# A change to a kernel

A Trainium2 kernel in raw Bass. Each change is traced through the code before it is run; then its result is given, and at the end why.

## The inputs

From the reference program:

~~~python
D_MODEL = 1024
BATCH = 1
SEQ = 512
DEPTH = 2
D_FF = 4 * D_MODEL
NORM_EPS = 1e-6
N_EVEN = (DEPTH + 1) // 2
N_ODD = DEPTH // 2
GDN_HEADS = 8
GDN_HEAD_DIM = 64
GDN_WIDTH = GDN_HEADS * GDN_HEAD_DIM
GDN_CONV = 4
GDN_CHUNK = 64
SC_WIDTH = D_MODEL - GDN_WIDTH
SC_CONV = 3
EVEN_IN = 4 * GDN_WIDTH + 2 * GDN_HEADS + 3 * SC_WIDTH
NSA_HEADS = 16
NSA_HEAD_DIM = D_MODEL // NSA_HEADS
NSA_KV_GROUPS = 4
NSA_HPG = NSA_HEADS // NSA_KV_GROUPS
NSA_KV_WIDTH = NSA_KV_GROUPS * NSA_HEAD_DIM
CMP_BLOCK = 32
CMP_STRIDE = 16
CMP_HIDDEN = 256
SEL_BLOCK = 64
N_SELECT = 16
WINDOW = 512
Q_BLOCK = 128
ODD_IN = NSA_HEADS * NSA_HEAD_DIM + 6 * NSA_KV_WIDTH + 3 * NSA_HEADS
ROPE_THETA = 500000.0
ROPE_DIM = NSA_HEAD_DIM // 4
N_HEADS = D_MODEL // 128
QK_NOPE_DIM = 64
QK_ROPE_DIM = 32
QK_HEAD_DIM = QK_NOPE_DIM + QK_ROPE_DIM
V_HEAD_DIM = 64
ATTN_WIDTH = N_HEADS * V_HEAD_DIM
Q_LORA_RANK = D_MODEL // 4
KV_LORA_RANK = D_MODEL // 4
ROPE_THETA_2 = 10000.0
N_BRANCHES = 2
def setup_inputs(seed=0):
    out = dict(first_inputs(seed))
    for name, value in second_inputs(seed + 1).items():
        if name != "x":
            out[name + "_2"] = value
    return out
def setup_inputs(seed=0):
    import zlib
    import numpy as np
    out = dict(_drawn_inputs(seed))
    spreads = {}
    factors = {'mix_norm': 4.146,
     'mlp_norm': 5.125,
     'final_norm': 5.281,
     'ev_o_norm': 8.0,
     'od_cmp_pos': 3.553,
     'norm_g_2': 4.035,
     'q_latent_g_2': 8.0,
     'kv_latent_g_2': 8.0,
     'w_uq_2': 3.502,
     'q_head_g_2': 8.0,
     'k_head_g_2': 8.0,
     'b_merge_2': 7.545}
    for name, (base, spread) in spreads.items():
        noise = np.random.default_rng([zlib.crc32(name.encode()), seed]).standard_normal(out[name].shape)
        drawn = base * np.exp(spread * noise) if base else spread * noise
        out[name] = jnp.asarray(drawn.astype(out[name].dtype))
    for name, factor in factors.items():
        out[name] = (out[name] * factor).astype(out[name].dtype)
    return out
~~~

## The kernel

This version passes the check below. Parts that the changes do not touch are left out, as marked.

~~~python
import numpy as np
from concourse import mybir
F32 = mybir.dt.float32
F32R = mybir.dt.float32r
BF16 = mybir.dt.bfloat16
ACT = mybir.ActivationFunctionType
ALU = mybir.AluOpType
AX = mybir.AxisListType.X
P = 128
T = 512
D = 1024
KT = D // P
NT = T // P
FF_PARTS = 4
RING = 3
TILES = 8
GEMM_BANKS = 4
EPS = 1e-6
GDN_H, GDN_D = 8, 64
NSA_H, NSA_D, NSA_G = 16, 64, 4
N_CMP = T // 16
KC_ROW = (T + 16) // 2
MLA_H, MLA_QK, MLA_NOPE, MLA_ROPE = 8, 96, 64, 32
FG = 4
ROPE_SWAP = np.roll(np.arange(MLA_ROPE), MLA_ROPE // 2)
LAYERS2 = 2
NEG = -1e30
NSA_HEADS = [4 * (2 * (j // 4) + s) + j % 4 for j in range(8) for s in range(2)]
def columns(widths):
    at, out = 0, {}
    for name, width in widths:
        out[name] = (at, width)
        at += width
    return out, at
COMMON, COMMON_N = columns([("ident", P), ("ones", P)])
# ... lines 36 to 38 left out
PHASE_N = max(PHASE0_N, PHASE1_N, PHASE2_N)
PARAMS, PARAMS_N = columns([
# ... lines 41 to 85 left out
def stream_of(inp):
    blocks = []
    def pad(w, cols):
        return np.pad(w, ((0, 0), (0, cols - w.shape[1])))
    def add(tiles):
        tiles = list(tiles)
        assert len(tiles) % TILES == 0
        for n in range(0, len(tiles), TILES):
            blocks.append(np.concatenate(tiles[n:n + TILES], 1))
    def out_major(w):
        return [w[k:k + P, m:m + P] for m in range(0, w.shape[1], P) for k in range(0, w.shape[0], P)]
    def in_major(w):
        return [w[k:k + P, m:m + P] for k in range(0, w.shape[0], P) for m in range(0, w.shape[1], P)]
    def mlp(layer):
        up, down = inp["w_up"][layer], inp["w_down"][layer]
        for q in range(FF_PARTS):
            add(out_major(up[:, q * D:(q + 1) * D]))
            add(out_major(down[q * D:(q + 1) * D]))
# ... lines 104 to 108 left out
    for m in range(4):
        for first in (2064 + 512, 2064 + 1024, 2064):
            add(out_major(w[:, first + m * P:first + (m + 1) * P]))
    w = inp["ev_w_out"][0]
    add(out_major(w[512:]))
# ... lines 114 to 125 left out
    ang = 2 * np.pi * (np.arange(T)[:, None] * np.arange(T)[None, :] % T) / T
    dft_t = [np.cos(ang).astype(np.float32), np.sin(ang).astype(np.float32)]
    for l in range(LAYERS2):
        w = inp["w_in_2"][l]
        cq, ckv, kpe, za, uf, zf, ga, gf = np.split(w, np.cumsum([256, 256, 32, 512, 512, 512, 1024]), axis=1)
        kpe = np.concatenate([np.zeros((D, MLA_NOPE), w.dtype), kpe, kpe[:, ROPE_SWAP]], 1)
        for part in (cq, ckv, kpe, uf):
            add(out_major(part))
        uq = inp["w_uq_2"][l].reshape(256, MLA_H, MLA_QK)
        add(out_major(np.concatenate([uq, uq[:, :, MLA_NOPE + ROPE_SWAP]], 2).reshape(256, MLA_H * P)))
        ukv = inp["w_ukv_2"][l].reshape(256, MLA_H, 2, 64)
        add(out_major(ukv[:, :, 0].reshape(256, 512)))
        add(in_major(ukv[:, :, 1].reshape(256, 512)))
        add(out_major(za))
        add(out_major(zf))
        add(b for k in range(NT) for part in dft_t for b in in_major(part[k * P:(k + 1) * P]))
        pa, pf = out_major(inp["w_attn_proj_2"][l]), out_major(inp["w_fourier_proj_2"][l])
        for m in range(KT):
            add(out_major(ga[:, m * P:(m + 1) * P]))
            add(out_major(gf[:, m * P:(m + 1) * P]))
            add(pa[4 * m:4 * m + 4] + pf[4 * m:4 * m + 4])
        add(out_major(inp["w_out_2"][l]))
    return np.ascontiguousarray(np.stack(blocks))
def parameter_array(inp):
    out = np.zeros((P, PARAMS_N), np.float32)
    def put(name, a, n=0):
        at = PARAMS[name][0] + n
        out[:a.shape[0], at:at + a.shape[1]] = a
    def tiles(v):
        return v.reshape(-1, P).T
    out[:, PARAMS["eps"][0]] = EPS
    for l in range(2):
        put("mix_norm", tiles(inp["mix_norm"][l]), l * KT)
        put("mlp_norm", tiles(inp["mlp_norm"][l]), l * KT)
    put("final_norm", tiles(inp["final_norm"]))
    put("conv", inp["ev_qkv_conv"][0].reshape(4, 12, P).transpose(2, 1, 0).reshape(P, 48))
    put("sc_conv", inp["ev_sc_conv"][0].reshape(3, 4, P).transpose(2, 1, 0).reshape(P, 12))
    put("o_norm", np.tile(inp["ev_o_norm"][0], 2)[:, None])
    put("a_log", inp["ev_a_log"][0][:, None])
    put("dt_bias", inp["ev_dt_bias"][0][:, None])
    put("cmp_pos", inp["od_cmp_pos"][0].reshape(16, P).T)
    for k in range(2):
        put("cmp_k_w2", np.tile(inp["od_cmp_k_w2"][0][k * P:(k + 1) * P], (1, 2)), k * P)
        put("cmp_v_w2", inp["od_cmp_v_w2"][0][k * P:(k + 1) * P], k * NSA_D)
    for l in range(LAYERS2):
        put("norm2", tiles(inp["norm_g_2"][l]), l * KT)
        put("q_latent", tiles(inp["q_latent_g_2"][l]), l * 2)
        put("kv_latent", tiles(inp["kv_latent_g_2"][l]), l * 2)
        for name in ("q_head", "k_head"):
            gain = inp[name + "_g_2"][l]
            put(name, np.concatenate([gain, gain[MLA_NOPE + ROPE_SWAP]])[:, None], l)
        for branch in range(2):
            put("merge", tiles(inp["b_merge_2"][l, branch]), (l * 2 + branch) * KT)
    return out
L2_ORDER = [4, 5, 6, 7, 0, 1, 2, 3]
BESIDE = {2: [("gT",)], 3: [("gc",)], 4: [("gl",)], 5: [("gcr",)], **{6 + p: [("bb", p)] for p in range(4)}, 10: []}
for n, i in enumerate(L2_ORDER):
    BESIDE[3 + n] = BESIDE[3 + n] + [("l2", i)]
BESIDE_V = [[("pcT", n) for n in range(NT) if k == (0, 1, 3, 5)[n]] + [("rope", k)] for k in range(KT)]
ROPE_KEYS = {0: (8, 9), 2: (10, 11)}
SCAN_OUT = [(0,), (1, 2), (3, 4), (5,), (6, 7)]
DECAYED = ("gcb", "qk", "kk")
NORMS = [0, 1, 2, 3, "final", 4, 5]
def plan_core():
    block, bank, split = {}, {}, {}
    uses, fills, turn, at = [0] * 8, [0] * 8, [0, 0], 0
    def use(key, pool):
        b = pool * GEMM_BANKS + turn[pool] % 4
        turn[pool] += 1
        take(key, b, key[0] in DECAYED + ("kt", "vt") or pool == 1 and key[0] not in ("l2", "on", "lat", "hs2"))
    def take(key, b, announced=True):
        bank[key] = (b, uses[b], fills[b])
        uses[b] += 1
        fills[b] += announced
    def gemm(keys, blocks):
        nonlocal at
        for key in keys:
            block[key] = (at, at + blocks - 1)
            use(key, 0)
        at += blocks
    def scratch(*key):
        use(key, 1)
    def splits(*keys):
        for key in keys:
            split[key] = len(split)
    def norm(n):
        scratch("ssq", n)
        if n != "final":
            splits(*[("h", n, k) for k in range(KT)])
    def each(name, *rest, n):
        for m in range(n):
            gemm([(name, *rest, m)], 1)
    def mlp(layer):
        norm(2 * layer + 1)
        for q in range(FF_PARTS):
            each("up", layer, q, n=KT)
            splits(*[("a", layer, q, m) for m in range(KT)])
            each("down", layer, q, n=KT)
    norm(0)
    gemm([("ab",)], 1)
    each("qkv", n=12)
    each("z", n=4)
    for i in range(4):
        for name in ("cg", "hs", "bg"):
            gemm([(name, i)], 1)
        splits(("yb", i))
    for t in range(12):
        for key in BESIDE.get(t, ()):
            scratch(*key)
    for name in DECAYED:
        for s in range(2):
            use((name, s), 0)
    for p in range(4):
        for level in range(7):
            for name in (("y", "dx") if level else ("xt",)):
                for s in range(2):
                    scratch(name, 2 * p + s, level)
            if p == 0 and 1 <= level <= NT:
                use(("kt", level - 1), 0)
                use(("vt", level - 1), 0)
            if p < 3 and 1 <= level <= 2:
# ... lines 247 to 261 left out
    for m in range(0, KT, 2):
        gemm([("outb", m), ("outb", m + 1)], 1)
    for p in range(4):
        scratch("on", p)
    splits(*[("ya", p) for p in range(4)])
    for m in range(0, KT, 2):
        gemm([("out", 0, m), ("out", 0, m + 1)], 1)
# ... lines 269 to 340 left out
def halves(a, level, odd):
    return a.rearrange("p (g two e) -> p two g e", two=2, e=2 ** level)[:, odd]
def grouped(a, level):
    return a.rearrange("p (g e) -> p g e", e=2 ** level)
class Core:
    pass
def place(nc, c):
    at = (nc.sbuf_base + 63) // 64 * 64
    top = nc.sbuf_usable_end
    def put(name, shape, offset, dtype=F32):
        size = (4 * int(np.prod(shape[1:])) + 31) // 32 * 32
        assert offset + size <= top, (name, offset + size - top)
        return nc.alloc_sbuf_tensor_at(name, shape, dtype, offset=offset), offset + size
# ... lines 354 to 394 left out
    c.tok, o = put("tok", [P, 8, 32], o)
    c.S, o = put("S", [P, 4, GDN_D], o)
    MT_0, o = put("MT_0", [P, 2, T], o)
    c.notyet16, o = put("notyet16", [P, P], o, BF16)
# ... lines 399 to 457 left out
def add_semaphores(nc, ctx, c):
    def sem(name):
        return ctx.enter_context(nc.semaphore(name))
# ... lines 461 to 472 left out
    c.block_used = sem("block_used")
    c.split_src = sem("split_src")
    c.split_hi = sem("split_hi")
    c.split_lo = sem("split_lo")
# ... lines 477 to 523 left out
def program_tensor(pe, nc, c, block, bank, split):
# ... lines 525 to 527 left out
    def claim(key):
        b, n, _ = bank[key]
        if n:
            pe.wait_ge(c.bank_read[b], n)
        return c.psum[b]
    def fill(key):
        return c.bank_filled[bank[key][0]]
    def read(key):
        b, n, _ = bank[key]
        pe.wait_ge(c.bank_read[b], n + 1)
    def three(out, w_hi, w_lo, x_hi, x_lo, first, last):
        mm(out, w_hi, x_lo, start=first, stop=False)
        mm(out, w_lo, x_hi, start=False, stop=False)
        return mm(out, w_hi, x_hi, start=False, stop=last)
    def gemm(key, x_hi, x_lo, tile0=0, needs=None, cols=T, view=None):
        out = claim(key)[:, 0:cols]
        if view:
            out = view(out)
        for k in range(len(x_hi)):
            b, t = block[key][0] + (tile0 + k) // TILES, (tile0 + k) % TILES
            if k == 0 or t == 0:
                pe.wait_ge(c.w_lo_ready, b + 1)
            if needs:
                needs(k)
            w = slice(t * P, t * P + P)
            ins = three(out, c.w_hi[:, b % RING, w], c.w_lo[:, b % RING, w], x_hi[k], x_lo[k],
                        k == 0, k == len(x_hi) - 1)
            if t == TILES - 1:
                ins.then_inc(c.block_used, 1)
    def token_major(keys, x_hi, x_lo, n_in, needs=None, beside=None):
        outs = [claim(key) for key in keys]
        first, last = block[keys[0]]
        for k in range(n_in):
            b, half = first + k // 2, k % 2
            if half == 0:
                pe.wait_ge(c.w_lo_ready, b + 1)
# ... lines 564 to 574 left out
    def sum_squares(key, over, n=1, rows=P):
        out = claim(key)
        for k in range(n):
            i = sums[0]
            pe.wait_ge(c.sq_ready, i + 1)
            mm(out[0:rows, :], over, c.sq[0:rows, i % 2, :], start=k == 0, stop=k == n - 1).then_inc(c.sq_used, 1)
            sums[0] += 1
    def norm_sum(n):
        i = NORMS.index(n)
        out = claim(("ssq", n))
        pe.wait_ge(c.norm_sum, (i + 1) * (KT - 1))
        mm(out[:, :], ones, c.norm[:, i % 2, :], start=True, stop=True).then_inc(fill(("ssq", n)), 1)
    def tiles(t, n=KT, first=0):
        return [t[:, first + k, :] for k in range(n)]
    def parted(*key, first=0):
        return lambda k: pe.wait_ge(c.split_lo, split[(*key, first + k)] + 1)
    h_hi, h_lo = tiles(c.h_hi), tiles(c.h_lo)
    a_hi, a_lo = tiles(c.a_hi), tiles(c.a_lo)
    def mlp(layer):
        n = 2 * layer + 1
        for q in range(FF_PARTS):
            for m in range(KT):
                gemm(("up", layer, q, m), h_hi, h_lo, needs=parted("h", n) if q == m == 0 else None)
                if q == m == 0:
                    norm_sum(n)
            for m in range(KT):
                gemm(("down", layer, q, m), a_hi, a_lo, needs=parted("a", layer, q) if m == 0 else None)
# ... lines 602 to 658 left out
    for p in range(4):
# ... lines 660 to 666 left out
        for level in range(1, 6):
# ... lines 668 to 675 left out
            if p == 0 and level <= NT:
                ch = level - 1
                for name, first in (("kt", 4), ("vt", 8)):
                    out = claim((name, ch))
                    for n in range(4):
                        ins = nc.tensor.transpose(out[:, n * P:n * P + P], c.qkv[:, first + n, ch * P:ch * P + P], ident)
                    ins.then_inc(fill((name, ch)), 1)
            if p < 3:
# ... lines 684 to 705 left out
        for s in range(2):
            out = claim(("dx", 2 * p + s, 6))
            read(("y", 2 * p + s, 6))
            for ch in range(NT):
                ins = mm(out[low, ch * 64:ch * 64 + 64], c.Y[high, s, ch * 64:ch * 64 + 64], c.XT[high, s, ch * P + 64:ch * P + P],
                         start=True, stop=True)
            ins.then_inc(fill(("dx", 2 * p + s, 6)), 1)
        for s in range(2):
            h = 2 * p + s
            out = claim(("u", h))
            read(("dx", h, 6))
            if p == s == 0:
                read(("kt", NT - 1))
                read(("vt", NT - 1))
            for ch, t in enumerate(chunks):
                ins = mm(out[:, ch * 64:ch * 64 + 64], c.XT[:, s, t], c.vb[:, ch, h * 64:h * 64 + 64], start=True, stop=True)
            ins.then_inc(fill(("u", h)), 1)
            out = claim(("w", h))
            for ch, t in enumerate(chunks):
                ins = mm(out[64 * s:64 * s + 64, t], c.kbe[:, ch, h * 64:h * 64 + 64], c.XT[:, s, t], start=True, stop=True)
            ins.then_inc(fill(("w", h)), 1)
    for p in range(4):
        out = claim(("eg", p))
        mm(out[:, :], k0["pair_row"][0:8, p * P:p * P + P], c.gc_row[0:8, :], start=True, stop=True)\
            .then_inc(fill(("eg", p)), 1)
    def short_half(tiles_out):
        for m in tiles_out:
            gemm(("outb", m), a_hi[4:8], a_lo[4:8], tile0=4 * (m % 2), needs=parted("yb") if m == 0 else None)
    for h in range(GDN_H):
        read(("w", h))
    pe.wait_ge(c.qe_ready, 4)
    for ch, t in enumerate(chunks):
        if ch:
            read(("ds", ch - 1))
            for s in range(2):
                out, r = claim(("ws", ch, s)), slice(64 * s, 64 * s + 64)
                for p in range(4):
                    ins = mm(out[:, p * 64:p * 64 + 64], c.wT[r, p, t], c.S[r, p, :], start=True, stop=True)
                ins.then_inc(fill(("ws", ch, s)), 1)
        out = claim(("o", ch))
        if ch:
            read(("ws", ch, 1))
        else:
            pe.wait_ge(c.vnew_ready, 1)
        for h in range(GDN_H):
            r, p = slice(64 * (h % 2), 64 * (h % 2) + 64), h // 2
            o = out[r, p * P:p * P + P]
            if ch:
                mm(o, c.S[r, p, :], c.qkv[r, p, t], start=True, stop=False)
            ins = mm(o, c.vnew[:, h * 64:h * 64 + 64], (c.AT0, c.AT1)[h // 4][:, h % 4, t], start=ch == 0, stop=True)
        ins.then_inc(fill(("o", ch)), 1)
        out = claim(("ds", ch))
        for h in range(GDN_H):
            r, p = slice(64 * (h % 2), 64 * (h % 2) + 64), h // 2
            ins = mm(out[r, p * 64:p * 64 + 64], c.kd[:, ch, h * 64:h * 64 + 64], c.vnew[:, h * 64:h * 64 + 64],
                     start=True, stop=True)
        ins.then_inc(fill(("ds", ch)), 1)
        short_half(SCAN_OUT[ch])
    for p in range(4):
        sum_squares(("on", p), k0["blk64"])
    short_half(SCAN_OUT[NT])
    for m in range(KT):
        gemm(("out", 0, m), a_hi[0:4], a_lo[0:4], tile0=4 * (m % 2), needs=parted("ya") if m == 0 else None)
    mlp(0)
    gemm(("gl_gates",), h_hi, h_lo, needs=parted("h", 2))
    norm_sum(2)
    for name, n in (("kc", 2), ("vc", 2), ("q", 8)):
        for i in range(n):
            gemm((name, i), h_hi, h_lo)
    for kv in range(2):
        parted("kc", kv)(1)
        for m in range(2):
            rows = [[t[:, kv, :, pp:pp + 8 * (N_CMP - 1) + 1:8] for pp in range(16)] for t in (c.kc_hi, c.kc_lo)]
            gemm(("cmp1", kv, m), rows[0], rows[1], cols=5 * N_CMP,
                 view=lambda o: o.rearrange("p (g c) -> p g c", g=5))
    out = claim(("rcol",))
    pe.wait_ge(c.norm_ready, NORMS.index(2) + 1)
    for tt in range(NT):
        ins = mm(out[:, tt:tt + 1], c.norm[0:1, NORMS.index(2) % 2, tt * P:tt * P + P], ones[0:1, 0:1], start=True, stop=True)
    ins.then_inc(fill(("rcol",)), 1)
    out = claim(("gateT",))
    pe.wait_ge(c.gate_ready, 1)
    for tt in range(NT):
        ins = nc.tensor.transpose(out[:, 48 * tt:48 * tt + 48], c.gate_row[0:48, tt * P:tt * P + P], ident[0:48, 0:48])
    ins.then_inc(fill(("gateT",)), 1)
    gemm(("ks", 0), h_hi, h_lo)
    pa = {n: c.params[:, a:a + w] for n, (a, w) in PARAMS.items()}
    out = claim(("kcb",))
    read(("cmp1", 0, 0))
    read(("cmp1", 0, 1))
    for k in range(2):
        ins = mm(out[:, 0:P], pa["cmp_k_w2"][:, k * P:k * P + P], c.hid_k[:, k, :], start=k == 0, stop=k == 1)
    ins.then_inc(fill(("kcb",)), 1)
    gemm(("ks", 1), h_hi, h_lo)
    out = claim(("vcb",))
    read(("cmp1", 1, 0))
    read(("cmp1", 1, 1))
    for g in range(NSA_G):
        for k in range(2):
            ins = mm(out[:, g * 64:g * 64 + 64], c.hid_v[:, k, g * P:g * P + P], pa["cmp_v_w2"][:, k * 64:k * 64 + 64],
                     start=k == 0, stop=k == 1)
    ins.then_inc(fill(("vcb",)), 1)
    def block_scores(qt):
        out = claim(("sc", qt))
        for j in range(8):
            ins = mm(out[:, j * 64:j * 64 + 64], c.q[:, j, qt * P:qt * P + P], c.kcb[:, j // 4, :, :].rearrange("p s c -> p (s c)"),
                     start=True, stop=True)
        ins.then_inc(fill(("sc", qt)), 1)
    k1 = {n: c.phase1[:, a:a + w] for n, (a, w) in PHASE1.items()}
    pe.wait_ge(c.phase1_loaded, 16)
    def partners(i):
        out, src = claim(("rope", i)), c.q[:, i, :] if i < 8 else (c.ks, c.kw)[(i - 8) // 2][:, i % 2, :]
        if i >= 8:
            read((("ks", "kw")[(i - 8) // 2], i % 2))
        mm(out[:, :], k1["rot"], src, start=True, stop=True).then_inc(fill(("rope", i)), 1)
    read(("kcb",))
    read(("q", 7))
    for qt in range(NT):
        block_scores(qt)
        for i in ROPE_KEYS.get(qt, ()):
            partners(i)
        if qt < 2:
            gemm(("kw", qt), h_hi, h_lo)
    def beside_values(k):
        for name, i in BESIDE_V[k]:
            if name == "rope":
                partners(i)
                continue
            out = claim(("pcT", i))
            pe.wait_ge(c.cmp_p, i + 1)
            for n in range(4):
                ins = nc.tensor.transpose(out[:, n * P:n * P + P], c.cmp_e[:, i, n * P:n * P + P], ident)
            ins.then_inc(fill(("pcT", i)), 1)
# ... lines 839 to 884 left out
    for l in range(LAYERS2):
# ... lines 886 to 898 left out
        for i in range(4):
            gemm(("kn", l, i), cn_hi[2:4], cn_lo[2:4], tile0=2 * i, needs=parted("cn", l, first=2) if i == 0 else None)
        for batch in range(4):
            for h in range(4):
# ... lines 903 to 949 left out
        outs = [claim(("f", l, g)) for g in range(FG)]
        first = block[("f", l, 0)][0]
        for g in range(FG):
            for tt in range(NT):
                read(("dd", l, g, tt))
        for tt in range(NT):
            pe.wait_ge(c.w_lo_ready, first + tt + 1)
            for part in range(2):
                w, d = slice(part * T, part * T + T), slice(part * P, part * P + P)
                for g in range(FG):
                    slot = (first + tt) % RING
                    ins = three(outs[g][:, :], c.d_hi[:, tt, g, d], c.d_lo[:, tt, g, d], c.w_hi[:, slot, w], c.w_lo[:, slot, w],
                                tt == part == 0, tt == NT - 1 and part == 1)
# ... lines 963 to 971 left out
def x_final(eng, c, bank, n, k):
    if n == 0:
        eng.wait_ge(c.x_loaded[k // 2], 16)
        return
    if n == 4:
        eng.wait_ge(c.final_ready, k + 1)
        return
    key = {1: ("out", 0, k), 2: ("down", 0, FF_PARTS - 1, k), 3: ("out", 1, k), "final": ("down", 1, FF_PARTS - 1, k),
           5: ("out2", 0, k)}[n]
    b, use, _ = bank[key]
    eng.wait_ge(c.bank_read[b], use + 1)
def source_numbers(split):
    return {key: n for n, key in enumerate(k for k in split if k[0] in ("h", "ya", "cn", "m"))}
def program_scalar(act, nc, c, block, bank, split, n_blocks):
    f = nc.scalar.activation
    source = source_numbers(split)
    pa = {n: c.params[:, a:a + w] for n, (a, w) in PARAMS.items()}
    eps = pa["eps"]
    count = {"w": 0, "sq": 0, "used": 0, "rstd": 0, "step": 0, "norm_sq": 0}
    reader = [None, None]
    def weights(upto):
        while count["w"] <= min(upto, n_blocks - 1):
            b = count["w"]
            act.wait_ge(c.raw_loaded[b % RING], 16 * (b // RING + 1))
            if b >= RING:
                act.wait_ge(c.block_used, b - RING + 1)
            f(c.w_hi[:, b % RING, :], c.raw[:, b % RING, :], ACT.Copy).then_inc(c.w_hi_ready, 1)
            count["w"] += 1
    def product(key):
        weights(block[key][1] + 2)
        act.wait_ge(c.block_used, block[key][1] + 1)
        return c.psum[bank[key][0]]
    def filled(key):
        b, _, n = bank[key]
        act.wait_ge(c.bank_filled[b], n + 1)
        return c.psum[b]
    def read(key):
        b, n, _ = bank[key]
        act.wait_ge(c.bank_read[b], n + 1)
    def release(key):
        return c.bank_read[bank[key][0]]
    def step(ins):
        ins.then_inc(c.scalar_step, 1)
        count["step"] += 1
        act.wait_ge(c.scalar_step, count["step"])
    def square_buffer(i, sem, value):
        if reader[i % 2]:
            act.wait_ge(*reader[i % 2])
        reader[i % 2] = (sem, value)
        return c.sq[:, i % 2, :]
    def square(src, rows=P):
        i = count["sq"]
        f(square_buffer(i, c.sq_used, i + 1)[0:rows, :], src, ACT.Square).then_inc(c.sq_ready, 1)
        count["sq"] += 1
    def log_mean(dst, key, width, n=1, rows=P):
        count["used"] += n
        act.wait_ge(c.sq_used, count["used"])
        f(dst, c.psum[bank[key][0]][0:rows, :], ACT.Ln, bias=eps[0:rows, :], scale=1.0 / width).then_inc(release(key), 1)
    def rstds(keys, width, n=1):
        outs = [c.rstd[:, (count["rstd"] + i) % 2, :] for i in range(len(keys))]
        for key, out in zip(keys, outs):
            log_mean(out, key, width, n)
        for key, out in zip(keys, outs):
            read(key)
            f(out, out, ACT.Exp, scale=-0.5).then_inc(c.rstd_ready, 1)
        count["rstd"] += len(keys)
    def hi(key, dst, after=None):
        if after:
            read(after)
        elif key in source:
            act.wait_ge(c.split_src, source[key] + 1)
        f(dst, c.stage[:, split[key] % 3, :], ACT.Copy).then_inc(c.split_hi, 1)
    def norm_tile(n, k, split_too=True):
# ... lines 1045 to 1056 left out
    def norm_root(n):
        out = c.norm[:, NORMS.index(n) % 2, :]
        f(out, filled(("ssq", n))[:, :], ACT.Ln, bias=eps, scale=1.0 / D).then_inc(release(("ssq", n)), 1)
        read(("ssq", n))
        f(out, out, ACT.Exp, scale=-0.5).then_inc(c.norm_ready, 1)
    def products_before_norm(n, *key):
        for m in range(KT):
            passed(*key, m)
            if m:
                norm_tile(n, m - 1)
        norm_tile(n, KT - 1)
    def passed(*key):
        weights(block[key][1] + 2)
    def mlp(layer):
        weights(block[("up", layer, 0, 0)][1] + 2)
        norm_root(2 * layer + 1)
        for q in range(FF_PARTS):
            for m in range(KT):
                up, key, i = ("up", layer, q, m), ("a", layer, q, m), (layer * FF_PARTS + q) * KT + m
                passed(*up)
                read(up)
                act.wait_ge(c.split_lo, split[key] - 2)
                step(f(c.stage[:, split[key] % 3, :], c.relu[:, i % 2, :], ACT.Square))
                hi(key, c.a_hi[:, m, :])
            if q < FF_PARTS - 1:
                for m in range(KT):
                    passed("down", layer, q, m)
            else:
                products_before_norm((2, "final")[layer], "down", layer, q)
    act.dma_start(c.params[:, :], c.in_params).then_inc(c.params_loaded, 16)
    act.dma_start(c.common[:, :], c.in_common).then_inc(c.common_loaded, 16)
    act.dma_start(c.phase0[:, :], c.in_phase0).then_inc(c.phase0_loaded, 16)
    act.wait_ge(c.params_loaded, 16)
    for k in range(KT):
        norm_tile(0, k)
        if k == 0:
            weights(0)
    weights(block[("ab",)][1] + 2)
    norm_root(0)
    for i in range(12):
        passed("qkv", i)
        act.wait_ge(c.conv_ready, i + 1)
        f(c.qkv[:, i, :], c.qkv[:, i, :], ACT.Silu).then_inc(c.silu_done, 1)
    for i in range(4):
        passed("z", i)
        read(("z", i))
        f(c.z[:, i, :], c.z[:, i, :], ACT.Silu).then_inc(c.silu_done, 1)
    f(c.beta_row[0:8, :], c.beta_row[0:8, :], ACT.Sigmoid)
    step(f(c.e_row[0:8, :], c.e_row[0:8, :], ACT.Exp, scale=-1.0))
    f(c.tiny[0:8, 0:1], pa["a_log"][0:8, :], ACT.Exp).then_inc(c.a_exp_ready, 1)
    f(c.e_row[0:8, :], c.e_row[0:8, :], ACT.Ln, bias=c.common[0:8, P:P + 1]).then_inc(c.g_ln_ready, 1)
    for t in range(12):
        passed(("cg", "hs", "bg")[t % 3], t // 3)
        if t and t % 3 == 0:
            hi(("yb", t // 3 - 1), c.a_hi[:, 3 + t // 3, :], after=("bg", t // 3 - 1))
        n = t - 3
        if 0 <= n + 1 < 8:
            square(c.qkv[:, L2_ORDER[n + 1], :])
        if 0 <= n < 8:
            if n >= 2:
                act.wait_ge(c.l2_ready, n - 1)
            rstds([("l2", L2_ORDER[n])], 1.0)
    hi(("yb", 3), c.a_hi[:, 7, :], after=("bg", 3))
    act.wait_ge(c.ekd_in, 1)
    f(c.tok[:, 3, :], c.tok[:, 7, :], ACT.Exp).then_inc(c.ekd_ready, 1)
    f(c.tok[:, 4, :], c.tok[:, 2, :], ACT.Exp).then_inc(c.egt_ready, 1)
    def decays(p, s):
        h = 2 * p + s
        out = filled(("gcb", h))
        for ch in range(NT):
            t = slice(ch * P, ch * P + P)
            ins = f(c.MT[p % 2][:, s, t], out[:, t], ACT.Exp, bias=c.tok[:, 6, 8 * ch + h:8 * ch + h + 1])
        ins.then_inc(release(("gcb", h)), 1)
    decays(0, 0)
    decays(0, 1)
    for p in range(4):
        for level in range(7):
            for s in range(2):
                key, dst = (("y", 2 * p + s, level), c.Y) if level else (("xt", 2 * p + s, 0), c.X)
                part = (slice(64, P), slice(0, NT * 64)) if level == 6 else (slice(0, P), slice(0, T))
                f(dst[:, s, :][part], filled(key)[part], ACT.Copy).then_inc(release(key), 1)
            if p < 3 and 1 <= level <= 2:
                decays(p + 1, level - 1)
        for s in range(2):
            key, r = ("w", 2 * p + s), slice(64 * s, 64 * s + 64)
            f(c.wT[r, p, :], filled(key)[r, :], ACT.Copy).then_inc(release(key), 1)
    for p in range(4):
        f(c.egc[:, p, :], filled(("eg", p))[:, :], ACT.Exp).then_inc(release(("eg", p)), 1)
    for m in range(KT):
        passed("outb", m)
    read(("o", NT - 1))
    first = source[("ya", 0)]
    square(c.gdn_o[:, 0, :])
    square(c.gdn_o[:, 1, :])
    rstds([("on", 0), ("on", 1)], GDN_D)
    square(c.gdn_o[:, 2, :])
    square(c.gdn_o[:, 3, :])
    act.wait_ge(c.split_src, first + 2)
    rstds([("on", 2), ("on", 3)], GDN_D)
    for p in range(4):
        hi(("ya", p), c.a_hi[:, p, :])
    act.dma_start(c.phase1[:, :], c.in_phase1).then_inc(c.phase1_loaded, 16)
    products_before_norm(1, "out", 0)
    mlp(0)
    weights(block[("gl_gates",)][1] + 2)
    norm_root(2)
    read(("gl_gates",))
    f(c.gate_row[0:48, :], c.gate_row[0:48, :], ACT.Sigmoid).then_inc(c.gate_ready, 1)
    act.wait_ge(c.kc_pad, 2)
    for kv in range(2):
        f(c.kc_hi[:, kv, 4, 0:16], pa["cmp_pos"], ACT.Copy).then_inc(c.kc_hi_ready, 1)
        for i in range(2):
            key, bank_key = ("kc", kv, i), (("kc", "vc")[kv], i)
            passed(*bank_key)
            read(bank_key)
            tile = c.stage[:, split[key] % 3, :]
            for g in range(2):
                for s in range(2):
                    ins = f(c.kc_hi[64 * s:64 * s + 64, kv, 2 * i + g, 0:T // 2], tile[64 * g:64 * g + 64, s:T:2], ACT.Copy)
            ins.then_inc(c.split_hi, 1)
    passed("q", 7)
    for kv in range(2):
        for m in range(2):
            key, i = ("cmp1", kv, m), 2 * kv + m
            out = product(key)
            act.wait_ge(c.hid_bias, i + 1)
            dst, src = c.hid_k[:, m, :], out[:, 0:P]
            if kv:
                dst = c.hid_v[:, m, :].rearrange("p (g n c) -> p g n c", g=4, n=4)
                src = src.rearrange("p (g c) -> p g c", g=4).unsqueeze(2).to_broadcast([P, 4, 4, N_CMP])
            f(dst, src, ACT.Silu, bias=c.tiny[:, 8 + i:9 + i]).then_inc(release(key), 1)
    passed("ks", 0)
    key = ("kcb",)
    act.wait_ge(c.kcb_clear, 1)
    for s in range(2):
        rows = slice(64 * s, 64 * s + 64)
        src = filled(key)[rows, 0:P].rearrange("p (n s c) -> p n s c", s=2, c=N_CMP)[:, :, s]
        ins = f(c.kcb[rows, :, s, :], src, ACT.Copy)
    ins.then_inc(release(key), 1)
    passed("ks", 1)
    f(c.vcb[:, :, :].rearrange("p g d -> p (g d)"), filled(("vcb",))[:, 0:4 * NSA_D], ACT.Copy).then_inc(release(("vcb",)), 1)
    def block_exp(qt):
        act.wait_ge(c.cmp_shift, qt + 1)
        f(c.cmp_e[:, qt, :], c.cmp_s[:, qt, :], ACT.Exp).then_inc(c.cmp_exp, 1)
    def turned(qt):
        key = ("pcT", qt)
        f(c.pcT[:, :, qt * P:(qt + 1) * P], filled(key)[:, :].rearrange("p (i q) -> p i q", i=4), ACT.Copy)\
            .then_inc(release(key), 1)
    first = block[("v", 0)][0]
    passed("kw", 0)
    block_exp(0)
    passed("kw", 1)
    block_exp(1)
    weights(first + 2)
    block_exp(2)
    block_exp(3)
    turned(0)
    turned(1)
    weights(first + 3)
    turned(2)
    turned(3)
    passed("v", 0)
    items = [(j, s, qt) for j in range(8) for s in range(2) for qt in range(NT)]
    for i in range(len(items) + 2):
# ... lines 1221 to 1239 left out
    for l in range(LAYERS2):
        first = block[("cq", l, 0)][1]
        weights(first + 2)
        if l == 0:
            norm_root("final")
            weights(first + 3)
            for k in range(KT):
                norm_tile(4, k, split_too=False)
            weights(first + 4)
        norm_root(4 + l)
        for i in range(2):
            passed("ckv", l, i)
        passed("kpe", l, 0)
        passed("uf", l, 1)
        for which, name in enumerate(("cq", "ckv")):
            for i in range(2):
                read((name, l, i))
                square(c.c[:, 2 * which + i, :])
        passed("uf", l, 2)
        rstds([("lat", l, 0), ("lat", l, 1)], 2 * P, 2)
        passed("uf", l, 3)
        for i in range(4):
            hi(("cn", l, i), c.cn_hi[:, i, :])
        for h in range(MLA_H):
            key = ("uq", l, h)
            f(c.q2[:, h, :], product(key)[:, :], ACT.Copy).then_inc(release(key), 1)
        passed("kn", l, 3)
        def square_head(batch, i):
            h = 4 * (batch % 2) + i
            if batch < 2:
                read(("uq", l, h))
            else:
                read(("kn", l, h // 2))
                act.wait_ge(c.kpe_ready, l + 1)
            square((c.q2, c.k2)[batch // 2][0:MLA_QK, h, :], MLA_QK)
# ... lines 1275 to 1279 left out
        for batch in range(4):
# ... lines 1281 to 1295 left out
            for z in (2 * batch, 2 * batch + 1):
                passed(("za", "zf")[z // 4], l, z % 4)
            if batch < 3:
                square_head(batch + 1, 2)
# ... lines 1300 to 1322 left out
        for m in range(KT):
            for branch, name in enumerate(("ga", "gf")):
                key, at, gate = (name, l, m, 0), (l * 2 + branch) * KT + m, c.sig[:, 2 * (m % 2) + branch, :]
                passed(*key)
                read(key)
                f(gate, gate, ACT.Sigmoid, bias=pa["merge"][:, at:at + 1]).then_inc(c.sig_ready, 1)
            passed("yf2", l, m)
            if m:
                hi(("m", l, m - 1), c.m_hi[:, m - 1, :])
# ... lines 1332 to 1334 left out
        else:
            for m in range(KT):
                passed("out2", l, m)
def program_vector(dve, nc, c, block, bank, split):
    v = nc.vector
    tt_op, stt = v.tensor_tensor, v.scalar_tensor_tensor
    source = source_numbers(split)
    pa = {n: c.params[:, a:a + w] for n, (a, w) in PARAMS.items()}
    ident = c.common[:, 0:P]
    count = {"step": 0, "rstd": 0, "norm_sq": 0, "norm_sum": 0}
    def product(key):
        dve.wait_ge(c.block_used, block[key][1] + 1)
        return c.psum[bank[key][0]]
    def filled(key):
        b, _, n = bank[key]
        dve.wait_ge(c.bank_filled[b], n + 1)
        return c.psum[b]
    def read(key):
        b, n, _ = bank[key]
        dve.wait_ge(c.bank_read[b], n + 1)
    def release(key):
        return c.bank_read[bank[key][0]]
    def step(ins):
        ins.then_inc(c.vector_step, 1)
        count["step"] += 1
        dve.wait_ge(c.vector_step, count["step"])
    def rstd(rows=P):
        dve.wait_ge(c.rstd_ready, count["rstd"] + 1)
        count["rstd"] += 1
        return c.rstd[0:rows, (count["rstd"] - 1) % 2, :]
    def stage(key, writes=True):
        if writes and split[key] >= 3:
            dve.wait_ge(c.split_lo, split[key] - 2)
        return c.stage[:, split[key] % 3, :]
    def lo(key, hi, dst):
        dve.wait_ge(c.split_hi, split[key] + 1)
        tt_op(dst, stage(key, False), hi.bitcast(F32), ALU.subtract).then_inc(c.split_lo, 1)
    def norm_tile(n, k, gain=None):
        h, slot = 4 if n == "final" else n, NORMS.index(n) % 2
        if k < KT:
            x_final(dve, c, bank, n, k)
            if gain:
                v.tensor_scalar(stage(("h", h, k)), c.x[:, k, :], gain(k), None, ALU.mult).then_inc(c.split_src, 1)
        if k:
            count["norm_sq"] += 1
            if k > 1:
                add_square(slot)
            if gain:
                lo(("h", h, k - 1), c.h_hi[:, k - 1, :], c.h_lo[:, k - 1, :])
    def add_square(slot):
        i = count["norm_sum"]
        dve.wait_ge(c.norm_sq, count["norm_sq"])
        if i % (KT - 1):
            dve.wait_ge(c.norm_sum, i)
        tt_op(c.norm[:, slot, :], c.norm[:, slot, :], c.sq[:, i % 2, :], ALU.add).then_inc(c.norm_sum, 1)
        count["norm_sum"] += 1
    def gains(name, first):
        return lambda k: pa[name][:, first + k:first + k + 1]
    def root(n):
        i = NORMS.index(n)
        dve.wait_ge(c.norm_ready, i + 1)
        return c.norm[:, i % 2, :]
    def sums_before_norm(n, gain, *key):
        for m in range(KT):
            add_to_x((*key, m), m)
            norm_tile(n, m, gain)
        norm_tile(n, KT, gain)
    def add_to_x(key, m):
        out = product(key)
        tt_op(c.x[:, m, :], c.x[:, m, :], out[:, :], ALU.add).then_inc(release(key), 1)
    def mlp(layer, next_norm, gain):
        r = root(2 * layer + 1)
        for q in range(FF_PARTS):
            for m in range(KT + 1):
                if m < KT:
                    i, key = (layer * FF_PARTS + q) * KT + m, ("up", layer, q, m)
                    stt(c.relu[:, i % 2, :], product(key)[:, :], 0.0, r, ALU.max, ALU.mult).then_inc(release(key), 1)
                if m:
                    lo(("a", layer, q, m - 1), c.a_hi[:, m - 1, :], c.a_lo[:, m - 1, :])
            if q < FF_PARTS - 1:
                for m in range(KT):
                    add_to_x(("down", layer, q, m), m)
            else:
                sums_before_norm(next_norm, gain, "down", layer, q)
# ... lines 1419 to 1447 left out
    for t in range(13):
        for key in BESIDE.get(t - 1, ()):
            if key[0] == "l2":
                y = c.qkv[:, key[1], :]
                if key[1] < 4:
                    stt(y, y, GDN_D ** -0.5, rstd(), ALU.mult, ALU.mult).then_inc(c.l2_ready, 1)
                else:
                    tt_op(y, y, rstd(), ALU.mult).then_inc(c.l2_ready, 1)
# ... lines 1456 to 1500 left out
    def by_head(a):
        return a.rearrange("p (h d) -> p h d", h=GDN_H)
    def token_major(ch):
        def per_token(n):
            return c.tok[:, n, 8 * ch:8 * ch + 8].unsqueeze(2).to_broadcast([P, GDN_H, GDN_D])
        key = ("kt", ch)
        out = by_head(filled(key)[:, :])
        tt_op(by_head(c.kd[:, ch, :]), out, per_token(3), ALU.mult)
        tt_op(by_head(c.kbe[:, ch, :]), out, per_token(5), ALU.mult).then_inc(release(key), 1)
        key = ("vt", ch)
        tt_op(by_head(c.vb[:, ch, :]), by_head(filled(key)[:, :]), per_token(1), ALU.mult).then_inc(release(key), 1)
    def by_chunk(a):
        return a.rearrange("p (n i) -> p n i", n=NT)
    def level_mask(level):
        a = PHASE0["levels"][0] + level * P
        return c.phase0[:, a:a + P].unsqueeze(1).to_broadcast([P, NT, P])
    eye = ident.unsqueeze(1).to_broadcast([P, NT, P])
    def decay(p, name):
        for s in range(2):
            h, key = 2 * p + s, (name, 2 * p + s)
            decays = c.MT[p % 2][:, s, :]
            read(("gcb", h) if name == "qk" else ("qk", h))
            dst = decays if name == "kk" else (c.AT0, c.AT1)[h // 4][:, h % 4, :]
            tt_op(dst, filled(key)[:, :], decays, ALU.mult).then_inc(release(key), 1)
    decay(0, "qk")
    decay(0, "kk")
    for p in range(4):
        for s in range(2):
            if p:
                filled(("w", 2 * p - 2 + s))
            read(("kk", 2 * p + s))
            step(tt_op(by_chunk(c.ML[:, s, :]), by_chunk(c.MT[p % 2][:, s, :]), level_mask(0), ALU.mult))
            tt_op(by_chunk(c.XT[:, s, :]), eye, by_chunk(c.ML[:, s, :]), ALU.subtract).then_inc(c.xt_ready, 1)
        for level in range(7):
            for s in range(2):
                if level < 5:
                    if level:
                        filled(("y", 2 * p + s, level))
                    else:
                        dve.wait_ge(c.xt_ready, 2 * p + s + 1)
                    tt_op(by_chunk(c.ML[:, s, :]), by_chunk(c.MT[p % 2][:, s, :]), level_mask(level + 1), ALU.mult).then_inc(c.ml_ready, 1)
            for s in range(2) if level else ():
                key = ("dx", 2 * p + s, level)
                out, x, xt = filled(key), halves(c.X[:, s, :], level, 0), halves(c.XT[:, s, :], level, 1)
                if level < 6:
                    tt_op(x, x, grouped(out[:, 0:256], level), ALU.subtract)
                    tt_op(xt, xt, grouped(out[:, 256:T], level), ALU.subtract).then_inc(release(key), 1)
                else:
                    tt_op(xt[0:64], xt[0:64], grouped(out[0:64, 0:256], level), ALU.subtract).then_inc(release(key), 1)
            if p == 0 and 1 <= level <= NT:
                token_major(level - 1)
            if p < 3 and 3 <= level <= 4:
                decay(p + 1, DECAYED[level - 2])
        for s in range(2):
            key, h = ("u", 2 * p + s), 2 * p + s
            v.tensor_copy(c.u[:, :, h * 64:h * 64 + 64], filled(key)[:, 0:256].rearrange("p (n d) -> p n d", n=NT))\
                .then_inc(release(key), 1)
    for p in range(4):
        read(("eg", p))
        tt_op(c.qkv[:, p, :], c.qkv[:, p, :], c.egc[:, p, :], ALU.mult).then_inc(c.qe_ready, 1)
    for ch in range(NT):
        if ch:
            for s in range(2):
                key = ("ws", ch, s)
                half = [a.rearrange("p (a s d) -> p s a d", s=2, d=GDN_D)[:, s] for a in (c.vnew[:, :], c.u[:, ch, :])]
                out = filled(key)[:, 0:256].rearrange("p (a d) -> p a d", a=4)
                tt_op(half[0], half[1], out, ALU.subtract).then_inc(release(key), 1)
        else:
            read(("u", GDN_H - 1))
            v.tensor_copy(c.vnew[:, :], c.u[:, 0, :]).then_inc(c.vnew_ready, 1)
        t = slice(ch * P, ch * P + P)
        key = ("ds", ch)
        out = filled(key)[:, 0:256].rearrange("p (a d) -> p a d", a=4)
        if ch:
            read(("ds", ch - 1))
            step(tt_op(c.S[:, :, :], c.S[:, :, :], c.egc[:, :, ch * P + P - 1:ch * P + P].to_broadcast([P, 4, GDN_D]), ALU.mult))
            tt_op(c.S[:, :, :], c.S[:, :, :], out, ALU.add).then_inc(release(key), 1)
        else:
            v.tensor_copy(c.S[:, :, :], out).then_inc(release(key), 1)
        key = ("o", ch)
        v.tensor_copy(c.gdn_o[:, :, t], filled(key)[:, :].rearrange("p (a i) -> p a i", a=4)).then_inc(release(key), 1)
        for m in SCAN_OUT[ch - 1] if ch else ():
            add_to_x(("outb", m), m)
    for p in range(5):
        if p < 4:
            r, y = rstd(), c.gdn_o[:, p, :]
            read(("o", NT - 1))
            step(stt(y, y, pa["o_norm"], r, ALU.mult, ALU.mult))
            dve.wait_ge(c.silu_done, 12 + p + 1)
            tt_op(stage(("ya", p)), y, c.z[:, p, :], ALU.mult).then_inc(c.split_src, 1)
        if p:
            lo(("ya", p - 1), c.a_hi[:, p - 1, :], c.a_lo[:, p - 1, :])
    for m in SCAN_OUT[NT - 1] + SCAN_OUT[NT]:
        add_to_x(("outb", m), m)
    sums_before_norm(1, gains("mlp_norm", 0), "out", 0)
    mlp(0, 2, gains("mix_norm", KT))
    v.memset(c.kc_hi[:, :, :, :].bitcast(F32), 0.0).then_inc(c.kc_pad, 1)
    v.memset(c.kc_lo[:, :, :, :].bitcast(F32), 0.0).then_inc(c.kc_pad, 1)
    v.memset(c.kcb[:, :, :, :], 0.0).then_inc(c.kcb_clear, 1)
    r = root(2)
    key = ("gl_gates",)
    tt_op(c.gate_row[0:48, :], product(key)[0:48, :], r[0:48, :], ALU.mult).then_inc(release(key), 1)
    dve.wait_ge(c.kc_pad, 2)
    for n in range(5):
        if n < 4:
            kv, i = n // 2, n % 2
            bank_key = (("kc", "vc")[kv], i)
            tt_op(stage(("kc", kv, i)), product(bank_key)[:, :], r, ALU.mult).then_inc(release(bank_key), 1)
        if n:
            kv, i = (n - 1) // 2, (n - 1) % 2
            key = ("kc", kv, i)
            if i == 0:
                dve.wait_ge(c.kc_hi_ready, kv + 1)
                tt_op(c.kc_lo[:, kv, 4, 0:16], pa["cmp_pos"], c.kc_hi[:, kv, 4, 0:16].bitcast(F32), ALU.subtract)
            dve.wait_ge(c.split_hi, split[key] + 1)
            for g in range(2):
                for s in range(2):
                    rows = slice(64 * s, 64 * s + 64)
                    ins = tt_op(c.kc_lo[rows, kv, 2 * i + g, 0:T // 2], stage(key, False)[64 * g:64 * g + 64, s:T:2],
                                c.kc_hi[rows, kv, 2 * i + g, 0:T // 2].bitcast(F32), ALU.subtract)
            ins.then_inc(c.split_lo, 1)
    for i in range(8):
        stt(c.q[:, i, :], product(("q", i))[:, :], NSA_D ** -0.5, r, ALU.mult, ALU.mult).then_inc(release(("q", i)), 1)
    for kv in range(2):
        for m in range(2):
            i = 8 + 2 * kv + m
            v.tensor_copy(c.tiny[:, i:i + 1], product(("cmp1", kv, m))[:, P:P + 1]).then_inc(c.hid_bias, 1)
    v.tensor_copy(c.tiny[:, 20:24], filled(("rcol",))[:, 0:NT]).then_inc(release(("rcol",)), 1)
    v.tensor_copy(c.gate[:, :, :].rearrange("p a b -> p (a b)"), filled(("gateT",))[:, 0:NT * 48]).then_inc(release(("gateT",)), 1)
    read(("gateT",))
    def key_tile(name, i):
        dst = {"ks": c.ks, "kw": c.kw}[name]
        tt_op(dst[:, i, :], product((name, i))[:, :], r, ALU.mult).then_inc(release((name, i)), 1)
    def by_block(a):
        return a.rearrange("p (h c) -> p h c", h=NSA_H)
    def block_shift(qt):
        a = PHASE1["cmp_mask"][0] + qt * N_CMP
        top, scores = c.stat[:, 4 * qt, :], by_block(c.cmp_s[:, qt, :])
        mask = c.phase1[:, a:a + N_CMP].unsqueeze(1).to_broadcast([P, NSA_H, N_CMP])
        tt_op(scores, by_block(filled(("sc", qt))[:, :]), mask, ALU.add).then_inc(release(("sc", qt)), 1)
        read(("sc", qt))
        step(v.reduce_max(top, scores, axis=AX))
        step(v.tensor_scalar(top, top, -1e20, None, ALU.max))
        tt_op(scores, scores, top.unsqueeze(2).to_broadcast([P, NSA_H, N_CMP]), ALU.subtract).then_inc(c.cmp_shift, 1)
    def block_probs(qt):
        total, inverse, scale = [c.stat[:, 4 * qt + n, :] for n in (1, 2, 3)]
        e = by_block(c.cmp_e[:, qt, :])
        dve.wait_ge(c.cmp_exp, qt + 1)
        step(v.reduce_sum(total, e, axis=AX))
        step(v.tensor_scalar(total, total, 1e-30, None, ALU.max))
        step(v.reciprocal(inverse, total))
        step(tt_op(scale, inverse, c.gate[:, qt, 0:NSA_H], ALU.mult))
        tt_op(e, e, scale.unsqueeze(2).to_broadcast([P, NSA_H, N_CMP]), ALU.mult).then_inc(c.cmp_p, 1)
# ... lines 1654 to 1657 left out
    def rotate(i):
        key, b = ("rope", i), 2 * (i % 2)
        y = c.q[:, i, :] if i < 8 else (c.ks, c.kw)[(i - 8) // 2][:, i % 2, :]
        out = filled(key)
        tt_op(c.rope_t[:, b, :], y, k1["cos"], ALU.mult)
        tt_op(c.rope_t[:, b + 1, :], out[:, :], k1["sin"], ALU.mult).then_inc(release(key), 1)
        read(key)
        tt_op(y, c.rope_t[:, b, :], c.rope_t[:, b + 1, :], ALU.add).then_inc(c.rope_ready, 1)
# ... lines 1666 to 1718 left out
    for l in range(LAYERS2):
# ... lines 1720 to 1735 left out
        def group_out(g):
            key = ("uf", l, g)
            tt_op(c.u_f[:, g, :], product(key)[:, :], r, ALU.mult).then_inc(release(key), 1)
        group_out(0)
        group_out(1)
        for i in range(5):
            if i < 4:
                if i % 2 == 0:
                    root_c = rstd()
                w = pa[("q_latent", "kv_latent")[i // 2]][:, 2 * l + i % 2:2 * l + i % 2 + 1]
                stt(stage(("cn", l, i)), c.c[:, i, :], w, root_c, ALU.mult, ALU.mult).then_inc(c.split_src, 1)
            if i:
                lo(("cn", l, i - 1), c.cn_hi[:, i - 1, :], c.cn_lo[:, i - 1, :])
# ... lines 1749 to 1813 left out
        for m in range(KT + 1):
            if m < KT:
# ... lines 1816 to 1824 left out
                read(("yf2", l, m))
                tt_op(stage(("m", l, m)), g[0], g[1], ALU.add).then_inc(c.split_src, 1)
            if m:
                lo(("m", l, m - 1), c.m_hi[:, m - 1, :], c.m_lo[:, m - 1, :])
        if l < LAYERS2 - 1:
            sums_before_norm(5 + l, gains("norm2", (l + 1) * KT), "out2", l)
        else:
            for m in range(KT):
                add_to_x(("out2", l, m), m)
def count_squares(l):
    before = 8 + 4
    return before + (l + 1) * 4 + l * 2 * MLA_H
def build(nc, in_x, in_weights, in_common, in_phase0, in_phase1, in_phase2, in_params, out):
# ... lines 1838 to 1841 left out
    with ctx:
# ... lines 1843 to 1845 left out
        c.psum = [ctx.enter_context(nc.psum_tensor(f"bank{i}", [P, T], F32)) for i in range(8)]
# ... lines 1847 to 1869 left out
        def _(pool):
            def low_part(slot):
                return nc.gpsimd.tensor_tensor(c.w_lo[:, slot, :], c.raw[:, slot, :], c.w_hi[:, slot, :].bitcast(F32),
                                               ALU.subtract)
            with pool.Fori(0, n_blocks // RING) as turn:
                for slot in range(RING):
                    pool.wait_ge(c.w_hi_ready, turn * RING + slot + 1)
                    low_part(slot).then_inc(c.w_lo_ready, 1)
            for b in range(n_blocks // RING * RING, n_blocks):
                pool.wait_ge(c.w_hi_ready, b + 1)
                low_part(b % RING).then_inc(c.w_lo_ready, 1)
        @blocks.scalar
        def _(act):
            program_scalar(act, nc, c, block, bank, split, n_blocks)
        @blocks.vector
        def _(dve):
            program_vector(dve, nc, c, block, bank, split)
        @blocks.tensor
        def _(pe):
            program_tensor(pe, nc, c, block, bank, split)
def kernel(**inputs):
# ... lines 1891 to 1899 left out
    args = [nc.dram_tensor(name, a.shape, F32, kind="ExternalInput").ap() for name, a in arrays.items()]
    out = nc.dram_tensor("out", (D, T), F32, kind="ExternalOutput").ap()
# ... lines 1902 to 1905 left out
~~~

## The check

Each version is built for the chip and then run in the instruction-level simulator with its race detector on. The run must end, and the outputs must be finite and agree with the reference within bounds. A version can fail by a data race, a semaphore race, a deadlock, NaN or inf, wrong values, a read of memory that it has not written, or a refusal by the build. The simulator fills memory that was never written with NaN and refuses most reads of bytes that still belong to an earlier tile.

## Change 1, to the kernel above

~~~diff
--- before.py
+++ after.py
@@ -183,7 +183,7 @@
     BESIDE[3 + n] = BESIDE[3 + n] + [("l2", i)]
 BESIDE_V = [[("pcT", n) for n in range(NT) if k == (0, 1, 3, 5)[n]] + [("rope", k)] for k in range(KT)]
 ROPE_KEYS = {0: (8, 9), 2: (10, 11)}
-SCAN_OUT = [(0,), (1, 2), (3, 4), (5,), (6, 7)]
+SCAN_OUT = [(0,), (1,), (2, 3), (), (4, 5), (6, 7)]
 DECAYED = ("gcb", "qk", "kk")
 NORMS = [0, 1, 2, 3, "final", 4, 5]
 def plan_core():
@@ -763,7 +763,8 @@
         short_half(SCAN_OUT[ch])
     for p in range(4):
         sum_squares(("on", p), k0["blk64"])
-    short_half(SCAN_OUT[NT])
+        if p % 2:
+            short_half(SCAN_OUT[NT + p // 2])
     for m in range(KT):
         gemm(("out", 0, m), a_hi[0:4], a_lo[0:4], tile0=4 * (m % 2), needs=parted("ya") if m == 0 else None)
     mlp(0)
@@ -1145,15 +1146,14 @@
     for m in range(KT):
         passed("outb", m)
     read(("o", NT - 1))
-    first = source[("ya", 0)]
     square(c.gdn_o[:, 0, :])
     square(c.gdn_o[:, 1, :])
     rstds([("on", 0), ("on", 1)], GDN_D)
     square(c.gdn_o[:, 2, :])
     square(c.gdn_o[:, 3, :])
-    act.wait_ge(c.split_src, first + 2)
-    rstds([("on", 2), ("on", 3)], GDN_D)
     for p in range(4):
+        if p == 2:
+            rstds([("on", 2), ("on", 3)], GDN_D)
         hi(("ya", p), c.a_hi[:, p, :])
     act.dma_start(c.phase1[:, :], c.in_phase1).then_inc(c.phase1_loaded, 16)
     products_before_norm(1, "out", 0)
@@ -1582,6 +1582,9 @@
         for m in SCAN_OUT[ch - 1] if ch else ():
             add_to_x(("outb", m), m)
     for p in range(5):
+        if p == 2:
+            for m in SCAN_OUT[NT - 1] + SCAN_OUT[NT]:
+                add_to_x(("outb", m), m)
         if p < 4:
             r, y = rstd(), c.gdn_o[:, p, :]
             read(("o", NT - 1))
@@ -1590,7 +1593,7 @@
             tt_op(stage(("ya", p)), y, c.z[:, p, :], ALU.mult).then_inc(c.split_src, 1)
         if p:
             lo(("ya", p - 1), c.a_hi[:, p - 1, :], c.a_lo[:, p - 1, :])
-    for m in SCAN_OUT[NT - 1] + SCAN_OUT[NT]:
+    for m in SCAN_OUT[NT + 1]:
         add_to_x(("outb", m), m)
     sums_before_norm(1, gains("mlp_norm", 0), "out", 0)
     mlp(0, 2, gains("mix_norm", KT))
~~~

### Trace

1. The hunks, in diff order.
 - `SCAN_OUT` changes from `[(0,), (1, 2), (3, 4), (5,), (6, 7)]` to `[(0,), (1,), (2, 3), (), (4, 5), (6, 7)]`. It distributes the eight `outb` products, which use pool 0 banks, weight blocks, `block_used` and `bank_read`.
 - `program_tensor`: the tail `short_half(SCAN_OUT[NT])` goes. Inside the `("on", p)` loop, p = 1 issues `SCAN_OUT[4]` and p = 3 issues `SCAN_OUT[5]`. This touches `sq_ready`, `sq_used`, `block_used` and `a_hi[4:8]`.
 - `program_scalar`: `first` and the wait `c.split_src, first + 2` go. The second `rstds` moves between `hi(("ya", 1))` and `hi(("ya", 2))`. This touches `c.rstd`, `split_src` and `split_hi`.
 - `program_vector`: at p = 2 it adds `SCAN_OUT[3] + SCAN_OUT[4]` to `c.x`.
 - `program_vector`: after the loop it adds `SCAN_OUT[5]`.

2. Coverage of m. TensorE issues 0 at ch 0, 1 at ch 1, 2 and 3 at ch 2, nothing at ch 3, then 4 and 5 after `on` 1, then 6 and 7 after `on` 3. VectorE adds 0 at ch 1, 1 at ch 2, 2 and 3 at ch 3, 4 and 5 at p = 2 (`() + (4, 5)`), and 6 and 7 after the loop. Each product is issued once and added once, in ascending order on both engines.

3. Does the new split break the planned banks? `plan_core` calls `gemm([("outb", m), ("outb", m + 1)], 1)` for m = 0, 2, 4, 6, so the eight take pool 0 banks in rotation and `outb 4` reuses the bank of `outb 0`. `claim` for 4 to 7 needs the reads of 0 to 3, which VectorE issues at ch 1, 2, 3 and 3. `("out", 0, 0)` to `("out", 0, 3)` reuse the banks of 4 to 7, whose adds come at p = 2 and after the loop. The order within pool 0 is the planned one, so the bank numbers hold.

4. Block numbers. Let B be the block of `outb` 0 and 1. Then 2 and 3 are in B+1, 4 and 5 in B+2, 6 and 7 in B+3. `stream_of` agrees: `out_major(w[512:])` is 8 × 4 = 32 tiles, four blocks of 8. In `gemm`, `ins.then_inc(c.block_used, 1)` fires only for `t == TILES - 1`. With `tile0=4 * (m % 2)` and four k, m even covers tiles 0 to 3 and m odd covers 4 to 7. So `block_used` moves only at m = 1, 3, 5 and 7, and reaches B+1, B+2, B+3 and B+4 there.

5. Does any scan-time add wait for a product not yet issued? VectorE's `product` waits for `block[key][1] + 1`. The add of 0 at ch 1 needs B+1, from m = 1, which TensorE issues at ch 1 after `("ds", 1)`. VectorE handles `ws`, `ds` and `o` of ch 1 before the add, so TensorE is not held. The add of 1 at ch 2 needs the same value. The adds of 2 and 3 at ch 3 need B+2, from m = 3, issued at ch 2. The scan itself closes.

6. ScalarE's weight supply has not changed but meets the moved products. It runs `for m in range(KT): passed("outb", m)`, then `read(("o", NT - 1))`, then `square(c.gdn_o[:, 0, :])`. `passed` is `weights(block[key][1] + 2)`. For each block b not yet converted, `weights` executes `act.wait_ge(c.block_used, b - RING + 1)` with `RING = 3`.
 - m = 0: up to B+2, last wait `block_used >= B`: products before `outb`.
 - m = 2: b = B+3, wait B+1: the m = 1 product, TensorE ch 1.
 - m = 4: b = B+4, wait B+2: the m = 3 product, TensorE ch 2.
 - m = 6: b = B+5, wait B+3: the m = 5 product.

 The cap `n_blocks - 1` does not remove the last one, because the `out` and MLP blocks follow. An earlier call could not have passed it either, since every conversion of B+5 carries that wait.

7. Where is m = 5 issued now? On TensorE, after the ch 3 body with the empty `SCAN_OUT[3]`, the order is `sum_squares(("on", 0))`, `sum_squares(("on", 1))`, then `short_half((4, 5))`. `sum_squares` executes `pe.wait_ge(c.sq_ready, i + 1)` ahead of its matmul. The eight l2 sums precede it; `count_squares` states `before = 8 + 4`, so these four are numbers 8 to 11. The first waits for `sq_ready >= 9`.

 Who gives the ninth increment? ScalarE's `square(c.gdn_o[:, 0, :])`, the first square after the `passed("outb", m)` loop. `norm_tile` is partly left out, but the printed reader in `add_square` waits on `norm_sq`, and the 8 + 4 count leaves no norm square among these.

8. The cycle: ScalarE stands at `block_used >= B+3` in `passed("outb", 6)`. TensorE stands at `sq_ready >= 9` before products 4 and 5. The missing `block_used` increment comes only from product 5, and the missing `sq_ready` only from the square behind the ScalarE wait. The Trainium skill, on the tensor engine, says matmuls start and complete in program order and that only weight loads are pulled ahead, so product 5 cannot overtake the sums. ScalarE is a strict FIFO behind its own wait.

 The old table put 4 at ch 2 and 5 at ch 3, ahead of every `on` sum. There `block_used` reached B+3 without any square, which explains why the old order ran.

9. Can VectorE break the cycle? After ch 3 it enters p = 0 and calls `rstd()`, waiting for `rstd_ready`, which ScalarE gives after the squares. It stops as well. GpSimd only turns `w_hi_ready` into `w_lo_ready` and increments neither missing semaphore.

10. Is the removed `split_src` wait a loss? `rstds` for `on` 2 and 3 overwrites the two `c.rstd` slots read by VectorE at p = 0 and 1. `hi(("ya", 1))` now precedes it and waits `c.split_src, source[key] + 1`, which is `first + 2`, the same value. VectorE's p = 1 product comes after its stepped `stt` that read the slot. That suspicion closes.

11. Do the adds at p = 2 add another cycle? They need B+3, again product 5. `lo(("ya", 1))` comes after them, while ScalarE's second `rstds` needs only `split_src` and the sums of squares. `stage(("ya", 3))` needs the lo of `ya` 0, done at p = 1. No second cycle appears.

12. Weighing. Bank order, x coverage and the `rstd` reuse hold. The block-ring cycle between ScalarE and TensorE depends only on fixed counts, occurs on every schedule, and comes before any output is written. The lines left out in `build` and `add_semaphores` supply neither missing increment. The forecast is a hang at `sq_ready >= 9` against `block_used >= B+3`.

Verdict before the run: it deadlocks (chance of passing: 3 in 100).

### Result

The version deadlocked.

~~~text
DeadlockException: Deadlock detected!
simulate(): machine quiescent with 11 timeline(s) still parked — deadlock:
  Core 0: PE waits for ACT, ACT waits for PE.
  The program has branches, so an instruction said to be still to come may never run.
  Core 0: PE is stuck at I-9305 (Matmult, kernel.py:580): sq_ready (Sem137) is 8 and must be >= 9. ACT I-663 (Activation, kernel.py:1025) would add 1, but comes 2 instructions after I-660, where ACT is stuck; 43 more instructions would add to it.
  Core 0: ACT is stuck at I-660 (Activation, kernel.py:999): block_used (Sem131) is 31 and must be >= 32. PE I-9336 (Matmult, kernel.py:541) would add 1, but comes 28 instructions after I-9305, where PE is stuck; 284 more instructions would add to it.
  Core 0: SP is stuck at I-19696 (FusedRegOps, just before kernel.py:1863): w_lo_ready (Sem130) is 34 and must be >= 35. PL I-221 (TensorTensor, kernel.py:1875) adds 1 on each pass of its loop, and PL is stuck in that loop at I-225; 3 more instructions would add to it.
  Core 0: PL is stuck at I-225 (TensorTensor, kernel.py:1875): w_hi_ready (Sem129) is 34 and must be >= 35. ACT I-660 (Activation, kernel.py:999) would add 1, but ACT is stuck at it; 281 more instructions would add to it.
  Core 0: DVE is stuck at I-4227 (EventSemaphore, just before kernel.py:1591): rstd_ready (Sem142
~~~

## Trying a fix

Steps 6 to 8 found it: ACT's `block_used` 31 against 32 is `passed("outb", 6)`, and PE's `sq_ready` 8 against 9 is the first `on` sum ahead of product 5. The repair must give both `on` squares before ScalarE waits for that product.

~~~diff
--- before.py
+++ after.py
@@ -1144,5 +1144,5 @@
     for p in range(4):
         f(c.egc[:, p, :], filled(("eg", p))[:, :], ACT.Exp).then_inc(release(("eg", p)), 1)
-    for m in range(KT):
+    for m in range(KT - 2):
         passed("outb", m)
     read(("o", NT - 1))
@@ -1150,4 +1150,6 @@
     square(c.gdn_o[:, 1, :])
     rstds([("on", 0), ("on", 1)], GDN_D)
+    for m in range(KT - 2, KT):
+        passed("outb", m)
     square(c.gdn_o[:, 2, :])
     square(c.gdn_o[:, 3, :])
~~~

Before the squares ScalarE now waits only for B+2, from product 3 in the scan. Products 4 and 5 use block B+2, already converted, so they follow the two sums and release B+5. Block B+4 for `out` is ready too, and its successor waits for product 7, after all four squares. The risk is an ordering or aliasing hazard in left-out placement lines that the deadlock hid; the `o` read and the `sq_used` waits still stand, so this weighs little. Chance of passing: 88 in 100.

The patched version passed the check.

The run confirms that the cycle is gone and that no check fails on another fault; the patched version was not run on a chip. The patch cures the fault and keeps the whole change, but squares 2 and 3 now stand behind the wait for product 5; the calls for 6 and 7 could follow those squares. The forecast's "its successor waits for product 7" is false: B+5 waits for product 5, and B+6 for product 7.

## Why change 1 failed

A wait must not precede, on its own queue, the increment that its producer needs. Here that wait is the `RING` wait in `weights`. Before the change, products 4 and 5 were issued inside the scan, ahead of every `on` sum, so the prefetch needed no square. A chip would hang too (not run): these are real semaphore waits, and the Trainium skill, on debugging hangs, lists an unsatisfiable set of waits as a cause.

The trace in hindsight. Steps 6 to 8 decided it. The result settles the doubt in step 7, which leaned on the partly left-out `norm_tile`: no square of the left-out lines had given the ninth `sq_ready`, since the count is 8 at the stop. It also confirms step 9, with VectorE held at `rstd_ready`. Steps 10 and 11, which closed the removed `split_src` wait and the adds at p = 2, agree with the patched version, which keeps both parts of the change and passed.

To carry over. When products that free a weight ring are moved behind work fed by another engine, compute for each ring prefetch on that engine which product its `block_used` wait needs, and check that neither this product nor anything queued ahead of it on its own engine waits, directly or through another engine, for something queued after the prefetch.
